# A change to a kernel

A Trainium2 kernel in Tile. Each change is traced through the code before it is run; then its result is given, and at the end why.

## The inputs

From the reference program:

~~~python
D_MODEL = 1024
BATCH = 1
SEQ = 2048
DEPTH = 1
HG_HEADS = 8
HG_DK = 128
HG_DV = D_MODEL // HG_HEADS
HG_CHUNK = 64
RET_HEADS = 8
RET_DV = D_MODEL // RET_HEADS
RET_DK = RET_DV // 2
RET_CHUNK = 128
ROPE_BASE = 10000.0
EPS = 1e-6
HG_Q = HG_HEADS * HG_DK
HG_V = HG_HEADS * HG_DV
RET_Q = RET_HEADS * RET_DK
RET_V = RET_HEADS * RET_DV
SPLITS = [HG_Q, HG_Q, HG_V, HG_V, RET_Q, RET_Q, RET_V, RET_V, D_MODEL, D_MODEL]
D_IN = sum(SPLITS)
kernel_name = "hybrid_hgrn2_retention_gated_block"
_drawn_inputs = setup_inputs
def setup_inputs(seed: int = 0) -> dict:
    key = jax.random.key(seed)
    ks = jax.random.split(key, 12)
    f32 = jnp.float32
    x = jax.random.normal(ks[0], (BATCH, SEQ, D_MODEL), f32)
    c = jax.random.normal(ks[1], (BATCH, D_MODEL), f32)
    norm_g = 1.0 + 0.05 * jax.random.normal(ks[2], (DEPTH, D_MODEL), f32)
    w_ada = 0.5 * D_MODEL ** -0.5 * jax.random.normal(ks[3], (DEPTH, D_MODEL, 3 * D_MODEL), f32)
    b_ada = 0.02 * jax.random.normal(ks[4], (DEPTH, 3 * D_MODEL), f32)
    w_in = D_MODEL ** -0.5 * jax.random.normal(ks[5], (DEPTH, D_MODEL, D_IN), f32)
    hg_lb_logits = 0.5 * jax.random.normal(ks[6], (DEPTH + 1, HG_Q), f32)
    hg_norm_g = 1.0 + 0.05 * jax.random.normal(ks[7], (DEPTH, HG_V), f32)
    ret_norm_g = 1.0 + 0.05 * jax.random.normal(ks[8], (DEPTH, RET_V), f32)
    w_out = D_MODEL ** -0.5 * jax.random.normal(ks[9], (DEPTH, D_MODEL, D_MODEL), f32)
    final_g = 1.0 + 0.05 * jax.random.normal(ks[10], (D_MODEL,), f32)
    return {"x": x, "c": c, "norm_g": norm_g, "w_ada": w_ada, "b_ada": b_ada,
            "w_in": w_in, "hg_lb_logits": hg_lb_logits, "hg_norm_g": hg_norm_g,
            "ret_norm_g": ret_norm_g, "w_out": w_out, "final_g": final_g}
def setup_inputs(seed=0):
    import zlib
    import numpy as np
    out = dict(_drawn_inputs(seed))
    spreads = {}
    factors = {'norm_g': 4.096, 'b_ada': 3.833, 'hg_lb_logits': 8.0, 'hg_norm_g': 8.0, 'ret_norm_g': 8.0}
    for name, (base, spread) in spreads.items():
        noise = np.random.default_rng([zlib.crc32(name.encode()), seed]).standard_normal(out[name].shape)
        drawn = base * np.exp(spread * noise) if base else spread * noise
        out[name] = __import__('jax').numpy.asarray(drawn.astype(out[name].dtype))
    for name, factor in factors.items():
        out[name] = (out[name] * factor).astype(out[name].dtype)
    return out
~~~

## The kernel

This version passes the check below. Parts that the changes do not touch are left out, as marked.

~~~python
from contextlib import ExitStack, contextmanager
from itertools import chain
import concourse.bass as bass
import concourse.tile as tile
from concourse import mybir
from concourse.masks import make_identity
from concourse._compat import with_exitstack
F32 = mybir.dt.float32
F32R = mybir.dt.float32r
I32 = mybir.dt.int32
U8 = mybir.dt.uint8
AF = mybir.ActivationFunctionType
ALU = mybir.AluOpType
AX = mybir.AxisListType
PSUM = bass.MemoryType.PSUM
DRAM = bass.MemoryType.DRAM
EPS = 1e-6
D = 1024
L = 2048
P = 128
KT = D // P
H = 8
NP = H // 2
SB = 1024
NSB = L // SB
BLK = 512
NBLK = SB // BLK
CH = SB // P
NQP = 4
NV = 8
NRAW = 2
RING = 9
NGA = 6
GAP = 9.0
NPD = 3
LAG = 4
@with_exitstack
def tile_hybrid(ctx: ExitStack, tc: tile.TileContext, a: dict, out: bass.AP):
    nc = tc.nc
    V, S, G = nc.vector, nc.scalar, nc.gpsimd
    class InOrder:
        def __init__(self):
            self.on = False
        def matmul(self, **kw):
            made = nc.tensor.matmul(**kw)
            return tc.keep_in_program_order(made) if self.on else made
        def transpose(self, **kw):
            made = nc.tensor.transpose(**kw)
            return tc.keep_in_program_order(made) if self.on else made
    PE = InOrder()
    cpool = ctx.enter_context(tc.tile_pool(name="cpool", bufs=1))
    hpool = ctx.enter_context(tc.tile_pool(name="hpool", bufs=1))
    wpool = ctx.enter_context(tc.tile_pool(name="wpool", bufs=1))
    upool = ctx.enter_context(tc.tile_pool(name="upool", bufs=1))
    dpool = ctx.enter_context(tc.tile_pool(name="dpool", bufs=1, space=DRAM))
    pp = ctx.enter_context(tc.tile_pool(name="pp", bufs=1, space=PSUM))
    def dense_ps(name):
        return pp.tile([P, 512], F32, name=name, tag="pd", bufs=NPD)
    small = {"o": 2, "lv": 1}
    def small_ps(name, tag):
        return pp.tile([P, 512], F32, name=name, tag=tag, bufs=small[tag])
    def const(name, shape, src, dt=F32):
        t = cpool.tile(shape, dt, name=name, tag=name)
        nc.sync.dma_start(out=t, in_=src)
        return t
    lates = []
    def const_(name, shape, src, dt=F32):
        t = cpool.tile(shape, dt, name=name, tag=name)
        lates.append((t, src))
        return t
    def late_consts():
        m32 = upool.tile([P, 512], I32, name="m32", tag="sg", bufs=3)
        nc.sync.dma_start(out=m32[:, 0:66], in_=a["msk"])
        G.tensor_copy(
            out=msk, in_=m32[:, 0:64].rearrange("p (l t) -> p l t", l=4).unsqueeze(2).broadcast_to([P, 4, 16, 16])
        )
        G.tensor_copy(out=dmsk, in_=m32[:, 64:66].unsqueeze(1).broadcast_to([P, 16, 2]))
        for t, src in lates:
            nc.sync.dma_start(out=t, in_=src)
    ident = cpool.tile([P, P], F32, name="ident", tag="ident")
    make_identity(nc, ident)
    mhalf = cpool.tile([P, 1], F32, name="mhalf", tag="mhalf")
    V.memset(mhalf, -0.5)
    ones = cpool.tile([P, P], F32, name="ones", tag="ones")
# ... lines 85 to 87 left out
    def rstd_of(dst, ss, width, n, eps=None):
        if eps is None:
            G.tensor_scalar(out=ss, in0=ss, scalar1=1.0 / n, scalar2=EPS, op0=ALU.mult, op1=ALU.add)
        else:
            V.scalar_tensor_tensor(out=ss, in0=ss, scalar=1.0 / n, in1=eps, op0=ALU.mult, op1=ALU.add)
        G.tensor_tensor(out=dst, in0=ss, in1=mhalf.broadcast_to([P, width]), op=ALU.pow)
    lbt = cpool.tile([P, 4 * H], F32, name="lbt", tag="lbt")
    lb = cpool.tile([P, H], F32, name="lb", tag="lb")
    omlb = cpool.tile([P, H], F32, name="omlb", tag="omlb")
# ... lines 97 to 104 left out
    sc = cpool.tile([P, KT], F32, name="sc", tag="sc")
# ... lines 106 to 112 left out
    def ada_load(kt):
        for i in range(2):
            if kt % 2 or not kt:
                was[kt, i] = hpool.tile([P, D], F32, name=f"wa{kt}_{i}", tag="h1", bufs=8)
            elif i == 0:
                both = upool.tile([P, 2049], F32, name=f"wa{kt}", tag="k", bufs=1)
                was[kt, 0], was[kt, 1] = both[:, 0:D], both[:, D : 2 * D]
            nc.sync.dma_start(out=was[kt, i], in_=a["w_ada"][kt, i])
    def ada_row_of_c():
        scb = hpool.tile([P, D], F32, name="scb", tag="h1", bufs=8)
        dgs = upool.tile([P, 2049], F32, name="dgs", tag="k", bufs=1)
        for i in range(2):
            dg = dgs[:, i * 512 : (i + 1) * 512]
            for k4 in range(4):
                kt = 4 * i + k4
                V.tensor_scalar(
                    out=dg[:, k4 * P : (k4 + 1) * P], in0=ident, scalar1=sc[:, kt : kt + 1], scalar2=None, op0=ALU.mult
                )
            ps = dense_ps(f"scp{i}")
            PE.matmul(out=ps, lhsT=ones, rhs=dg, start=True, stop=True)
            V.tensor_copy(out=scb[:, i * 512 : (i + 1) * 512], in_=ps)
        return scb
    def ada(kt, scb):
        m = cpool.tile([P, 2], F32, name=f"modp{kt}", tag=f"modp{kt}")
        for i in range(2):
            w = was[kt, i]
            V.tensor_tensor_reduce(
                out=w, in0=w, in1=scb, scale=1.0, scalar=bad[:, i * KT + kt : i * KT + kt + 1], op0=ALU.mult, op1=ALU.add,
                accum_out=m[:, i : i + 1],
            )
        V.tensor_tensor(out=m[:, 1:2], in0=m[:, 1:2], in1=ng[:, kt : kt + 1], op=ALU.mult)
        modp[kt], amul[kt] = m[:, 0:1], m[:, 1:2]
    def ada_row(j):
        acc = upool.tile([P, 512], F32, name=f"acc{j}", tag="qk", bufs=2)
        bg_ = upool.tile([P, 512], F32, name=f"gate{j}", tag="tr", bufs=3)
        nc.sync.dma_start(out=bg_, in_=a["bgate"][:, j * 512 : (j + 1) * 512].broadcast_to([P, 512]))
        for k2 in range(KT // 2):
            w = wpool.tile([P, 2, 512], F32, name=f"wg{j}_{k2}", tag="raw", bufs=NRAW)
            nc.sync.dma_start(out=w, in_=a["w_gate"][j, 2 * k2 : 2 * k2 + 2].rearrange("k p n -> p k n"))
            for i in range(2):
                kt = 2 * k2 + i
                if kt == 0:
                    V.tensor_scalar(out=acc, in0=w[:, i, :], scalar1=sc[:, 0:1], scalar2=None, op0=ALU.mult)
                else:
                    V.scalar_tensor_tensor(
                        out=acc, in0=w[:, i, :], scalar=sc[:, kt : kt + 1], in1=acc, op0=ALU.mult, op1=ALU.add
                    )
            yield
        for _ in range(3):
            yield
        ps = small_ps(f"gps{j}", "lv")
        PE.matmul(out=ps, lhsT=ones, rhs=acc, start=True, stop=True)
# ... lines 165 to 167 left out
    msk = cpool.tile([P, 4, 16, 16], U8, name="msk", tag="msk")
    dmsk = cpool.tile([P, 16, 2], U8, name="dmsk", tag="dmsk")
# ... lines 170 to 172 left out
    af = cpool.tile([P, 16, P], F32, name="af", tag="af")
    G.memset(af, 0.0)
    ad = cpool.tile([P, 16, 32], F32, name="ad", tag="ad")
    G.memset(ad, 0.0)
    state = [cpool.tile([P, P], F32, name=f"st{h}", tag=f"st{h}") for h in range(H)]
    rstate = [cpool.tile([P, P], F32, name=f"rs{p}", tag=f"rs{p}") for p in range(NP)]
    mT_dram = dpool.tile([H, P, L], F32, name="mT_dram", tag="mT_dram")
    class Background:
        def __init__(self):
            self.lanes = []
            self.side = []
            self.late = []
            self.since = 0.0
            self.beat = 0.0
            self.bursts = 0
            self.now = 0.0
            self.posts = []
            self.hold = None
        def burst(self):
            if self.hold is None:
                return self.one_burst()
            with tc.issue_after(self.hold):
                return self.one_burst()
# ... lines 196 to 213 left out
        def merges(self):
            for m in list(self.late):
                if m():
                    self.late.remove(m)
        def post(self, wait, fn):
            self.posts.append((self.now + wait, fn))
        def deliver(self, all_=False):
            for x in list(self.posts):
                if all_ or x[0] <= self.now:
                    self.posts.remove(x)
                    x[1]()
        def aside(self):
            done = False
            for g in list(self.side):
                try:
                    done = not next(g) or done
                except StopIteration:
                    self.side.remove(g)
                    done = True
            return done
        def tick(self, w):
            self.since += w
            self.beat += w
            self.now += w
            self.deliver()
            if self.beat >= 4.0:
                self.beat = 0.0
                self.aside()
            if self.since >= GAP:
                if self.burst():
                    self.since = 0.0
        def force(self):
            self.since = 0.0
            posted = len(self.posts) > 0
            self.deliver(True)
            return self.burst() | self.aside() | posted
        def drain(self):
            while self.force():
                pass
    bg = Background()
    held = {}
    def take(tag, cap):
        while held.get(tag, 0) >= cap:
            if not bg.force():
                raise RuntimeError(f"no {tag} is freed")
        held[tag] = held.get(tag, 0) + 1
    def give(tag, n=1):
        held[tag] -= n
    hts = {}
    def load_x(t, n=2, nm="xn"):
        halves = {}
        for i in range(2):
            for tt in range(t, t + n):
                halves[tt, i] = upool.tile([P, 512], F32, name=f"{nm}{tt}_{i}", tag="v", bufs=NV)
                nc.sync.dma_start(out=halves[tt, i], in_=a["x"][tt * P : (tt + 1) * P, i * 512 : (i + 1) * 512])
        return [[halves[tt, i] for i in range(2)] for tt in range(t, t + n)]
    def load_x2(t, xt):
        nc.sync.dma_start(out=xt, in_=a["x"][t * P : (t + 1) * P, :])
        return [xt[:, 0:512], xt[:, 512:1024]]
    def x_rstd(t, xt, nm, both=False):
        ss = upool.tile([P, 2], F32, name=f"xss{nm}", tag="ss", bufs=4)
        for i in range(2):
            sq = upool.tile([P, 512], F32, name=f"sq{nm}_{i}", tag=("sg", "tr")[both and i], bufs=3)
            if both and i:
                V.tensor_tensor_reduce(
                    out=sq, in0=xt[i], in1=xt[i], scale=1.0, scalar=0.0, op0=ALU.mult, op1=ALU.add,
                    accum_out=ss[:, i : i + 1],
                )
            else:
                S.activation(out=sq, in_=xt[i], func=AF.Square, accum_out=ss[:, i : i + 1])
        r = upool.tile([P, 2], F32, name=f"xr{nm}", tag="rr", bufs=4)
        V.tensor_tensor(out=r[:, 0:1], in0=ss[:, 0:1], in1=ss[:, 1:2], op=ALU.add)
        rstd_of(r[:, 0:1], r[:, 0:1], 1, D)
        return r[:, 0:1]
    def pair_h(nm, i):
        t = hpool.tile([P, 2, 512], F32R, name=nm, tag=f"h{i}", bufs=8)
        return t[:, 0, :], t[:, 1, :]
    def split_h(b, kt, pre, part=None):
        if part:
            hi, lo = hts[b, kt]
        else:
            hi, lo = hts[b, kt] = pair_h(f"h{b}_{kt}", b % 2)
        sl = slice(0, 512) if part is None else slice(part, part + 256)
        n = sl.stop - sl.start
        hi, lo = hi[:, sl], lo[:, sl]
        h32 = upool.tile([P, 512], F32, name=f"h32_{b}_{kt}_{sl.start}", tag="sg", bufs=3)[:, 0:n]
        S.activation(out=h32, in_=pre[:, 0:n], func=AF.Identity, scale=amul[kt], bias=modp[kt])
        S.activation(out=hi, in_=h32, func=AF.Copy)
        return V.tensor_tensor(out=lo, in0=h32, in1=hi, op=ALU.subtract)
    def first_tr(t0, xs, kt):
        ps = small_ps(f"xps{t0}_{kt}", "lv" if t0 else "o")
        for n, t in enumerate(range(t0, t0 + (2 if t0 else 4))):
            PE.transpose(
                out=ps[:, n * P : (n + 1) * P], in_=xs[t][kt // 4][:, (kt % 4) * P : (kt % 4 + 1) * P], identity=ident
            )
        return ps
    rbs = {}
    def block_r(b):
        rb = upool.tile([P, 512], F32, name=f"rb{b}", tag="qk", bufs=2)
        for t in range(4):
            xt = []
            for i in range(2):
                xt.append(upool.tile([P, 512], F32, name=f"xt{b}_{t}_{i}", tag="tr", bufs=3))
                nc.sync.dma_start(out=xt[i], in_=a["x"][(4 * b + t) * P : (4 * b + t + 1) * P, i * 512 : (i + 1) * 512])
            yield
            r = x_rstd(t, xt, f"b{b}_{t}")
            dg = upool.tile([P, P], F32, name=f"dgr{b}_{t}", tag="dgr", bufs=1)
            G.tensor_scalar(out=dg, in0=ident, scalar1=r, scalar2=None, op0=ALU.mult)
            yield
            yield
            yield
            ps = small_ps(f"rb{b}_{t}", "lv")
            PE.matmul(out=ps[:, 0:P], lhsT=ones, rhs=dg, start=True, stop=True)
            S.activation(out=rb[:, t * P : (t + 1) * P], in_=ps[:, 0:P], func=AF.Copy)
        rbs[b] = rb
    def block_h(b):
        xs = {}
        def load(kt):
            take("v", NV)
            xs[kt] = upool.tile([P, 512], F32, name=f"xT{b}_{kt}", tag="v", bufs=NV)
            nc.sync.dma_start(out=xs[kt], in_=a["x_t"][kt, :, b * BLK : (b + 1) * BLK])
        load(0)
        load(1)
        for kt in range(KT):
            while b not in rbs:
                yield True
            x = xs[kt]
            V.tensor_tensor(out=x, in0=x, in1=rbs[b], op=ALU.mult)
            give("v")
            split_h(b, kt, x)
            if kt + 2 < KT:
                load(kt + 2)
            yield
    wseq = []
    for sb in range(NSB):
        for p in range(NP):
            made = [(("a", sb, p), a["w_a"][p])]
            if p % 2 == 0:
                made.append((("b", sb, p), a["w_b"][p : p + 2]))
            made.insert(0 if sb == p == 0 else len(made), (("c", sb, p), a["w_c"][p]))
            wseq += made
            wseq.append((("d", sb, 2 * p), a["w_d"][2 * p]))
            wseq.append((("d", sb, 2 * p + 1), a["w_d"][2 * p + 1]))
    class Ring:
        def __init__(self):
            self.pairs = [(g, k2) for g in range(len(wseq)) for k2 in range(KT // 2)]
            self.raws = {}
            self.tiles = {}
            self.nraw = 0
            self.nsplit = 0
            self.nfree = 0
            self.ahead = NRAW
            self.lasts = []
        def load(self, upto):
            while self.nraw < min(upto, len(self.pairs)):
                g, k2 = self.pairs[self.nraw]
                key, src = wseq[g]
                w = wpool.tile([P, 2, 512], F32, name=f"w{key[0]}{g}_{k2}", tag="raw", bufs=NRAW)
                if key[0] == "b":
                    for j in range(2):
                        nc.sync.dma_start(out=w[:, :, j * 256 : (j + 1) * 256], in_=src[j, k2])
                else:
                    nc.sync.dma_start(out=w, in_=src[k2])
                self.raws[self.nraw] = w
                self.nraw += 1
        def pump(self, limit=RING):
            while self.nsplit < min(self.nfree + limit, KT * len(wseq)):
                i = self.nsplit
                key = wseq[i // KT][0]
                self.load(i // 2 + 1)
                w = self.raws[i // 2][:, i % 2, :]
                hi = wpool.tile([P, 512], F32R, name=f"wh{key[0]}{i}", tag="whi", bufs=RING)
                lo = wpool.tile([P, 512], F32R, name=f"wl{key[0]}{i}", tag="wlo", bufs=RING)
# ... lines 387 to 389 left out
                self.nsplit += 1
                self.load(self.nsplit // 2 + self.ahead)
        def release(self):
            self.nfree += 1
            self.pump()
    ring = Ring()
    def mm3(ps, lh, rh, first, last):
        PE.matmul(out=ps, lhsT=lh[0], rhs=rh[0], start=first, stop=False)
        PE.matmul(out=ps, lhsT=lh[0], rhs=rh[1], start=False, stop=False)
        return PE.matmul(out=ps, lhsT=lh[1], rhs=rh[0], start=False, stop=last)
    def group_tok(sb, key, c, nm):
        ps = dense_ps(f"{nm}_{sb * CH + c}")
        for kt in range(KT):
            tok_step(sb, key, c, ps, kt)
        return ps
    def group_two(sb, key, c, nm):
        pss = [dense_ps(f"{nm}_{sb * CH + c + i}") for i in range(2)]
        for kt in range(KT):
            for i in range(2):
                tok_step(sb, key, c + i, pss[i], kt)
        return pss
    def group_toks(sb, key, nm, c0=0, hook=None):
        for c in range(c0, CH - 2):
            yield c, group_tok(sb, key, c, nm)
        if hook:
            hook()
        yield from zip((CH - 2, CH - 1), group_two(sb, key, CH - 2, nm))
    def tok_step(sb, key, c, ps, kt):
        hh = hts[sb * NBLK + c // 4, kt]
        t = c % 4
        mm3(
            ps, (hh[0][:, t * P : (t + 1) * P], hh[1][:, t * P : (t + 1) * P]), ring.tiles[key, kt], kt == 0, kt == KT - 1
        )
        if c == CH - 1:
            ring.release()
        bg.tick(1.0)
    def group_ch(b, key, j, nm, last=False):
        ps = dense_ps(nm)
        for kt in range(KT):
            ws = ring.tiles[key, kt]
            mm3(
                ps,
# ... lines 432 to 436 left out
            if last:
                ring.release()
            bg.tick(1.0)
        return ps
    hdone, rdone = {}, {}
    us = {}
    NU = 2 * NBLK
    def unit_f(h, b, i, psf, f, k):
        sg = upool.tile([P, 512], F32, name=f"sgf{h}_{b}", tag="sg", bufs=3)
        S.activation(out=sg, in_=psf, func=AF.Sigmoid)
        if i == 0:
            V.memset(f[:, :, 512:513], 1.0)
        V.tensor_scalar(
            out=f[:, i, 0:512], in0=sg, scalar1=omlb[:, h : h + 1], scalar2=lb[:, h : h + 1], op0=ALU.mult, op1=ALU.add
        )
        V.tensor_scalar(
            out=k[:, i * 512 : (i + 1) * 512], in0=f[:, i, 0:512], scalar1=-1.0, scalar2=1.0, op0=ALU.mult, op1=ALU.add
        )
    def unit_q(h, b, i, psq, q):
        sg = upool.tile([P, 512], F32, name=f"sgq{h}_{b}", tag="sg", bufs=3)
        S.activation(out=sg, in_=psq, func=AF.Sigmoid)
        V.tensor_tensor(out=q[:, i * 512 : (i + 1) * 512], in0=psq, in1=sg, op=ALU.mult)
    def tree(p, sb, f, k, q):
        nm = f"{p}_{sb}"
        NC = 4 * NU
        f0 = upool.tile([P, NU], F32, name=f"f0{nm}", tag="f0", bufs=2)
# ... lines 463 to 466 left out
        qk0 = upool.tile([P, 32 * NU], F32, name=f"qk0{nm}", tag="qk0", bufs=1)
# ... lines 468 to 472 left out
        for li in range(7):
            m = 1 << li
            yield
            ps = small_ps(f"lv{nm}_{m}", "lv")
            qm, km = (z.rearrange("p (n two m) -> p n two m", two=2, m=m) for z in (q, kk))
# ... lines 478 to 484 left out
            if m < 16:
                for c in range(NC):
                    for u in range(4):
# ... lines 488 to 494 left out
                        )
            else:
                nr = 64 // m
                for n in range(NC * nr):
                    c, r0 = (n // nr, n % nr * 2 * m) if m < 64 else (n // 2, n % 2 * 64)
                    PE.matmul(
                        out=ps[r0 : r0 + m, c * m : (c + 1) * m], lhsT=km[:, n, 0, :], rhs=qm[:, n, 1, :],
                        start=True, stop=True,
                    )
            nb = 512 // (2 * m)
            t_cur = f[:, :, 1:513] if m == 1 else f[:, :, 0 : 2 * nb]
            tv = t_cur.rearrange("p j (n two) -> p j n two", two=2)
            qv = q.rearrange("p (j n two m) -> p j n two m", j=NU, two=2, m=m)[:, :, :, 1, :]
            kv = kk if m >= 16 else k[:, 1 : NU * 512 + 1]
            kv = kv.rearrange("p (j n two m) -> p j n two m", j=NU, two=2, m=m)[:, :, :, 0, :]
            V.tensor_tensor(out=qv, in0=qv, in1=tv[:, :, :, 0:1].broadcast_to([P, NU, nb, m]), op=ALU.mult)
# ... lines 511 to 526 left out
            elif m == 64:
                for u in range(2):
# ... lines 529 to 531 left out
                    )
            else:
                for r0 in range(0, P, 2 * m):
                    S.activation(
# ... lines 536 to 541 left out
        tl = upool.tile([P, NC], F32, name=f"tl{nm}", tag="tl", bufs=2)
# ... lines 543 to 546 left out
        for bb in range(NBLK):
            V.transpose(out=ff[:, bb * 1024 : (bb + 1) * 1024], in_=kk[:, bb * 1024 : (bb + 1) * 1024])
            dk = dpool.tile([P, 1024], F32, name=f"dk{nm}_{bb}", tag="dk", bufs=2 * NBLK)
            def fetch(bb=bb, dk=dk):
                for j in range(4):
                    nc.sync.dma_start(
                        out=placed[32 * j : 32 * j + 32, 8 * bb : 8 * bb + 8, :].rearrange("r c (i t) -> r c i t", i=4),
                        in_=dk.rearrange("(i r) (c j t) -> j r c i t", i=4, c=8, j=4)[j],
                    )
                age[bb] = bg.now
            def store(bb=bb, dk=dk, fetch=fetch):
                nc.sync.dma_start(out=dk, in_=ff[:, bb * 1024 : (bb + 1) * 1024])
                if bb == NBLK - 1:
                    give("f")
                bg.post(4.0, fetch)
            bg.post(5.0 + 2.0 * bb, store)
        for bb in range(NBLK):
            while bb not in age or bg.now < age[bb] + (9.0 if p or sb else 14.0):
                yield True
            us[p, sb * NBLK + bb] = (q, kk, tl, f0)
            yield
    def normed(pos, v, off, nm, gn, eps=None):
        ss = upool.tile([P, 2], F32, name=f"ss{nm}", tag="ss", bufs=4)
        rr = upool.tile([P, 2], F32, name=f"rr{nm}", tag="rr", bufs=4)
        junk = upool.tile([P, P], F32, name=f"jk{nm}", tag="jk", bufs=1)
        for i in range(2):
            S.activation(out=junk, in_=pos[i], func=AF.Square, accum_out=ss[:, i : i + 1])
        rstd_of(rr, ss, 2, P, eps)
        for i in range(2):
            V.scalar_tensor_tensor(
                out=v[:, off + i * P : off + (i + 1) * P], in0=pos[i], scalar=rr[:, i : i + 1],
                in1=gn[:, i * P : (i + 1) * P], op0=ALU.mult, op1=ALU.mult,
            )
    def hgrn_out(p, b0, vs, gn):
        scaled = set()
        def scale(b):
            if b and (p, b) in us and b not in scaled:
                for j in range(2):
                    st = state[2 * p + j]
                    V.tensor_scalar(out=st, in0=st, scalar1=us[p, b][3][:, b % NBLK * 2 + j : b % NBLK * 2 + j + 1], scalar2=None, op0=ALU.mult)
                scaled.add(b)
        for b in range(b0, b0 + NBLK):
            while (p, b) not in us:
                yield True
            if b and b not in scaled:
                scale(b)
                yield
            q, ktok, tl, f0 = us[p, b]
            for cc in range(4):
                gc = 4 * b + cc
                last = gc == L // P - 1
                while gc % CH >= len(vs):
                    yield True
                v = vs[gc % CH]
                po = small_ps(f"poh{p}_{gc}", "o" if rdone.get((p, b0 // NBLK * CH + CH - 1)) else "lv")
                for j in range(2):
                    c16 = 8 * (b % NBLK) + 4 * j + cc
# ... lines 604 to 611 left out
                if not last:
                    for j in range(2):
                        st, c16 = state[2 * p + j], 8 * (b % NBLK) + 4 * j + cc
                        x = po[:, (2 + j) * P : (3 + j) * P]
                        if gc == 0:
                            V.tensor_copy(out=st, in_=x)
                        else:
                            V.scalar_tensor_tensor(
                                out=st, in0=st, scalar=tl[:, c16 : c16 + 1], in1=x, op0=ALU.mult, op1=ALU.add
# ... lines 621 to 623 left out
                if cc == 3:
                    if b == b0 + NBLK - 1:
                        give("q")
                        give("k")
                    else:
                        scale(b + 1)
                yield
    sent_qk, turned_qk, rot = {}, {}, {}
    def rotate_products(p, gc, ps):
        nm = f"{p}_{gc}"
        qk = upool.tile([P, 512], F32, name=f"qk{nm}", tag="qk", bufs=2)
        tr = upool.tile([P, 512], F32, name=f"tr{nm}", tag="tr", bufs=3)
# ... lines 636 to 644 left out
    def rotate(p, gc, qk, tr):
# ... lines 646 to 651 left out
        kz = upool.tile([P, 256], F32, name=f"kz{nm}", tag="kz", bufs=3)
# ... lines 653 to 659 left out
        dm = dpool.tile([512, P], F32, name=f"qkT{nm}", tag="qkT", bufs=2 * CH)
        dz = dpool.tile([P, 256], F32, name=f"kz{nm}", tag="kzd", bufs=2 * CH)
        def send():
            for i in range(4):
                nc.sync.dma_start(
                    out=dm[:, 32 * i : 32 * i + 32].rearrange("(j a) t -> a j t", a=32),
                    in_=tr[32 * i : 32 * i + 32].rearrange("a (j t) -> a j t", t=32),
                )
            nc.sync.dma_start(out=dz, in_=kz)
            for w in range(2):
                sent_qk[p + w, gc] = (dm[256 * w : 256 * w + 256], dz[:, P * w : P * w + P])
                turned_qk[p + w, gc] = bg.now
        bg.post(4.0, send)
    def retention(p, sb, vs, gn, dT, go):
# ... lines 674 to 677 left out
        def fetch(n):
            g = g0 + n
            dm, dz = sent_qk[p, g]
            qks[n] = upool.tile([P, 2, P], F32, name=f"rqk{p}_{g}", tag="rqk", bufs=NQP)
            kzs[n] = upool.tile([P, P], F32, name=f"rkz{p}_{g}", tag="rkz", bufs=NQP)
            nc.sync.dma_start(out=qks[n], in_=dm.rearrange("(s p) t -> p s t", s=2))
            nc.sync.dma_start(out=kzs[n], in_=dz)
            age[n] = bg.now
        n = nf = 0
        while n <= CH:
            while nf < CH and nf <= n + 2 and turned_qk.get((p, g0 + nf), bg.now) < bg.now - 5.0:
                fetch(nf)
                nf += 1
            if not go or n > len(vs) or (n < CH and (n not in age or bg.now < age[n] + 6.0)):
                yield True
                continue
            m, g = n - 1, g0 + n - 1
            last = g == L // P - 1
            pt = pp.tile([P, 2, 512], F32, name=f"rt{p}_{g0 + n}", tag="rt", bufs=1)
# ... lines 697 to 709 left out
            if n < CH:
                scms[n] = upool.tile([P, 2, P], F32, name=f"scm{p}_{g0 + n}", tag="scm", bufs=2)
                V.tensor_tensor(out=scms[n], in0=pt[:, :, 0:P], in1=dT.rearrange("p (j t) -> p j t", j=2), op=ALU.mult)
            if n:
                if g == 0:
                    V.tensor_copy(out=rstate[p], in_=x)
                elif not last:
                    V.scalar_tensor_tensor(
                        out=rstate[p], in0=rstate[p], scalar=gC[:, p : p + 1], in1=x, op0=ALU.mult, op1=ALU.add
                    )
                yield "mid"
                for j in range(2):
                    PE.matmul(out=pos[j], lhsT=scms[m][:, j], rhs=vb[j], start=g == 0, stop=True)
                normed(pos, vs[m], 2 * P, f"r{p}_{g}", gn, epsx[:, h0 : h0 + 2])
                rdone[p, g] = True
            n += 1
            yield
    def gates(h, gc, ps):
        nm = f"{h}_{gc}"
        sg = upool.tile([P, 512], F32, name=f"sgg{nm}", tag="sg", bufs=3)
        S.activation(out=sg, in_=ps, func=AF.Sigmoid)
        take("ga", NGA)
        ga = upool.tile([P, 256], F32, name=f"ga{nm}", tag="ga", bufs=NGA)
        V.tensor_tensor(out=ga, in0=ps[:, 0:256], in1=sg[:, 0:256], op=ALU.mult)
        V.tensor_tensor(out=ga, in0=ga, in1=sg[:, 256:512], op=ALU.mult)
        return ga
    def merge(h, gc, ga, v):
        j = h % 2
        if not (hdone.get((h // 2, gc)) and rdone.get((h // 2, gc))):
            return False
        ov = v.rearrange("p (g j e) -> p g j e", g=2, j=2)[:, :, j, :]
# ... lines 741 to 746 left out
        def store():
            for i in range(4):
                t0 = gc * P + 32 * i
                nc.sync.dma_start(
                    out=mT_dram[h, :, t0 : t0 + 32].rearrange("(j a) t -> a j t", a=32),
                    in_=ga[32 * i : 32 * i + 32, P : 2 * P].rearrange("a (j t) -> a j t", t=32),
                )
            give("ga")
        bg.post(3.0, store)
        return True
    def do_pair(sb, p, hook):
        h0 = 2 * p
        vs = []
        def keep_v(c, ps):
            take("v", NV)
            v = upool.tile([P, 512], F32, name=f"v{p}_{sb * CH + c}", tag="v", bufs=NV)
            S.activation(out=v, in_=ps, func=AF.Copy)
            vs.append(v)
        go = []
        def start_ret():
            dT = upool.tile([P, 256], F32, name=f"dT{sb}_{p}", tag="dT", bufs=1)
            nc.sync.dma_start(out=dT, in_=a["dT"][:, h0 * P : (h0 + 2) * P])
            gn = upool.tile([P, 256], F32, name=f"gr{sb}_{p}", tag="gn1", bufs=1)
            nc.sync.dma_start(out=gn, in_=a["gn"][1, p : p + 1, :].broadcast_to([P, 256]))
            bg.lanes.insert(0, retention(p, sb, vs, gn, dT, go))
        def start_hgrn():
            gn = upool.tile([P, 256], F32, name=f"gh{sb}_{p}", tag="gn0", bufs=1)
            nc.sync.dma_start(out=gn, in_=a["gn"][0, p : p + 1, :].broadcast_to([P, 256]))
            bg.lanes.append(hgrn_out(p, sb * NBLK, vs, gn))
        def do_a(hook_last=None):
            for tag in "fkq":
                take(tag, 1)
            f = upool.tile([P, NU, 513], F32, name=f"f{p}_{sb}", tag="f", bufs=1)
            k = upool.tile([P, NU * 512 + 1], F32, name=f"k{p}_{sb}", tag="k", bufs=1)
            q = upool.tile([P, NU * 512], F32, name=f"q{p}_{sb}", tag="q", bufs=1)
            for bb in range(NBLK):
                b = sb * NBLK + bb
                for j in range(2):
                    h, i = h0 + j, 2 * bb + j
                    if hook_last and i == 2 * NBLK - 1:
                        hook_last()
                    unit_f(h, b, i, group_ch(b, ("a", sb, p), 2 * j, f"gf{h}_{b}"), f, k)
                    hook("a", 2 * i)
                    unit_q(h, b, i, group_ch(b, ("a", sb, p), 2 * j + 1, f"gq{h}_{b}", bb == NBLK - 1 and j == 1), q)
                    hook("a", 2 * i + 1)
            return tree(p, sb, f, k, q)
        def do_b(hook_last):
            if p % 2 == 0:
                made = []
                for c, ps in group_toks(sb, ("b", sb, p), f"gr{p}", 0, hook_last):
                    with tc.issue_after(ring.lasts[-3]):
                        made.append((p, sb * CH + c, *rotate_products(p, sb * CH + c, ps)))
                    if c != CH - 2:
                        with tc.issue_after(ring.lasts[-1]):
                            for m in made:
                                rotate(*m)
                        made = []
        def do_c():
            for c, ps in group_toks(sb, ("c", sb, p), f"gv{p}", len(vs)):
                keep_v(c, ps)
        if sb == 0 and p == 0:
            for pss in startup():
                for ps in pss:
                    keep_v(len(vs), ps)
        if p == 0:
            for nm in ("cos", "sin"):
                rot[nm] = upool.tile([P, 256], F32, name=f"{nm}{sb}", tag=nm, bufs=1)
                nc.sync.dma_start(out=rot[nm], in_=a[nm][:, sb * 256 : (sb + 1) * 256])
        if sb == 0 and p == 0:
            bg.lanes.append(do_a())
            bg.since = GAP - 4.0
            start_hgrn()
            do_b(start_ret)
            go.append(True)
            bg.since = GAP - 12.0
        else:
            made = do_a(start_ret if p % 2 else None)
            next(made)
            do_b(start_ret)
            bg.lanes.append(made)
            start_hgrn()
            go.append(True)
            bg.since = GAP - (8.0 if p % 2 else 12.0)
            do_c()
        for j in range(2):
            h = h0 + j
            for c, ps in group_toks(sb, ("d", sb, h), f"gg{h}"):
                gc = sb * CH + c
                ga = gates(h, gc, ps)
                bg.late.append(lambda h=h, gc=gc, ga=ga, c=c: merge(h, gc, ga, vs[c]))
                bg.merges()
                hook(f"g{j}", c)
    def steps(gen, n):
        for _ in range(n):
            if next(gen, None):
                raise RuntimeError("not ready")
    wod = {}
    def load_wo(nh):
        for k2 in range(KT // 2):
            w = wpool.tile([P, 2, 512], F32, name=f"wr{k2}_{nh}", tag="raw", bufs=NRAW)
            nc.sync.dma_start(out=w, in_=a["w_o"][k2, nh])
            for i in range(2):
                hi, lo = pair_h(f"wo{k2}_{nh}_{i}", nh)
                S.activation(out=hi, in_=w[:, i, :], func=AF.Copy)
                V.tensor_tensor(out=lo, in0=w[:, i, :], in1=hi, op=ALU.subtract)
                wod[2 * k2 + i, nh] = (hi, lo)
            yield
    mts = {}
    def out_m(t):
        mts[t] = []
        if t == 0:
            take("k", 1)
            pro["mr"] = upool.tile([P, 2049], F32, name="mr", tag="k", bufs=1)
        both = pro["mr"][:, t % 2 * 1024 : t % 2 * 1024 + 1024]
        for q4 in range(2):
            mr = both[:, q4 * 512 : (q4 + 1) * 512]
            nc.sync.dma_start(
                out=mr.rearrange("p (k t) -> p k t", t=P),
                in_=mT_dram[4 * q4 : 4 * q4 + 4, :, t * P : (t + 1) * P].rearrange("k p t -> p k t"),
            )
            hi = wpool.tile([P, 512], F32R, name=f"mh{t}_{q4}", tag="whi", bufs=RING)
            lo = wpool.tile([P, 512], F32R, name=f"ml{t}_{q4}", tag="wlo", bufs=RING)
            S.activation(out=hi, in_=mr, func=AF.Copy)
            V.tensor_tensor(out=lo, in0=mr, in1=hi, op=ALU.subtract)
            mts[t].append((hi, lo))
    pro = {}
    def hook(sb, p, g, c):
        if g == "a" and p == 0 and c < 4 and sb:
            if c == 0:
                pro["h"] = block_h(2 * sb + 1)
                while 2 * sb + 1 not in rbs:
                    bg.force()
            steps(pro["h"], 2)
        if g == "g0" and p == NP - 1 and sb + 1 < NSB and c == 0:
            bg.side.append(block_r(2 * sb + 2))
        if g == "g1" and p == NP - 1 and sb + 1 < NSB:
            if c == 0:
                bg.side.append(block_r(2 * sb + 3))
            if c == 3:
                pro["h"] = block_h(2 * sb + 2)
                while 2 * sb + 2 not in rbs:
                    bg.force()
            if c > 2:
                steps(pro["h"], (3, 3, 2, 0, 0)[c - 3])
        if g == "g1" and p == NP - 1 and sb == NSB - 1:
            if c == 0:
                pro["a"] = chain(ada_row(0), ada_row(1))
            steps(pro["a"], (4, 2, 3, 3)[c] if c < 4 else 1)
            if c == 3:
                pro["w"] = load_wo(0)
            if c > 3:
                steps(pro["w"], 1)
            if c == 6:
                out_m(0)
    @contextmanager
    def behind():
        traced = nc.cur_bb.bb.instructions
        with ExitStack() as order:
            for e in (mybir.EngineType.Activation, mybir.EngineType.DVE, mybir.EngineType.PE, mybir.EngineType.Pool):
                before = next((i for i in reversed(traced) if i.engine == e), None)
                if before is not None:
                    order.enter_context(tc.issue_after(before))
            yield
    def tile_steps(cs, pss, kt):
        wh, wl = ring.tiles[("c", 0, 0), kt]
        for n in range(3):
            for c in cs:
                hi, lo = (z[:, c % 4 * P : (c % 4 + 1) * P] for z in hts[c // 4, kt])
                PE.matmul(
                    out=pss[c], lhsT=(hi, hi, lo)[n], rhs=(wh, wl, wh)[n], start=n == 0 and kt == 0, stop=n == 2 and kt == KT - 1
                )
    def startup():
        xq = upool.tile([P, 2048], F32, name="xq", tag="q", bufs=1)
        xf = upool.tile([P, 2052], F32, name="xf", tag="f", bufs=1)
        at = [(xq, xf)[t // 2][:, t % 2 * 1024 : t % 2 * 1024 + 1024] for t in range(4)]
        xs = [load_x2(t, at[t]) for t in range(2)]
        ring.ahead = 1
        ada_load(0)
        xs += [load_x2(t, at[t]) for t in range(2, 4)]
        ring.load(1)
        ada_load(1)
        PE.on = True
        with behind():
            scb = ada_row_of_c()
        ada_load(2)
        xs += load_x(4)
        ring.load(2)
        ada_load(3)
        rs, tr = {}, {}
        def scale(t, i):
            S.activation(out=xs[t][i], in_=xs[t][i], func=AF.Copy, scale=rs[t])
        with behind():
            for t in range(4):
                rs[t] = x_rstd(t, xs[t], f"f{t}", True)
                scale(t, 0)
                if t == 1:
                    ada(0, scb)
            tr[0, 0] = first_tr(0, xs, 0)
            ring.pump(1)
            split_h(0, 0, tr[0, 0])
            ada(1, scb)
        pss = [dense_ps(f"gv0_{c}") for c in range(3)]
        pss.append(small_ps("gv0_3", "o"))
        two = pp.tile([P, 2, 512], F32, name="gv0_45", tag="rt", bufs=1)
        pss += [two[:, 0, :], two[:, 1, :]]
        for s in range(KT + LAG):
            k1 = s - LAG
            if s + 4 < KT:
                ada_load(s + 4)
            if s == KT - 1:
                xl = upool.tile([P, 2048], F32, name="xl", tag="q", bufs=1)
                xs += [load_x2(6 + i, xl[:, i * 1024 : i * 1024 + 1024]) for i in range(2)]
            with behind():
                if s + 1 < KT:
                    tr[0, s + 1] = first_tr(0, xs, s + 1)
                if -1 <= k1 < KT - 1:
                    tr[4, k1 + 1] = first_tr(4, xs, k1 + 1)
                if s < KT:
                    tile_steps(range(4), pss, s)
                if k1 >= 0:
                    tile_steps((4, 5), pss, k1)
            with behind():
                if s + 2 < KT:
                    ada(s + 2, scb)
                if s + 1 < KT:
                    ring.pump(s + 2)
                    split_h(0, s + 1, tr[0, s + 1])
                if -1 <= k1 < KT - 1:
                    split_h(1, k1 + 1, tr[4, k1 + 1], 0)
                if s < 2:
                    scale(2 * s, 1)
                    scale(2 * s + 1, 1)
                if s in (1, KT):
                    for t in range(4, 6) if s == 1 else range(6, 8):
                        rs[t] = x_rstd(t, xs[t], f"f{t}")
                if s in (2, KT + 1):
                    for t in range(4, 6) if s == 2 else range(6, 8):
                        scale(t, 0)
                        scale(t, 1)
            if s == KT - 1:
                yield pss[0:4]
        ring.ahead = NRAW
        tr[6, 0] = first_tr(6, xs, 0)
        with behind():
            split_h(1, 0, tr[6, 0], 256)
        yield pss[4:6]
        pss += [dense_ps(f"gv0_{c}") for c in (6, 7)]
        for kt in range(KT):
            if kt + 1 < KT:
                tr[6, kt + 1] = first_tr(6, xs, kt + 1)
                with behind():
                    split_h(1, kt + 1, tr[6, kt + 1], 256)
            tile_steps((6, 7), pss, kt)
            ring.release()
            bg.tick(2.0)
        with behind():
            late_consts()
        yield pss[6:8]
    for sb in range(NSB):
        for p in range(NP):
            do_pair(sb, p, lambda g, c: hook(sb, p, g, c))
    for _ in pro["a"]:
        pass
    pro["w"] = load_wo(1)
    fg = []
    fgs = upool.tile([P, 2052], F32, name="fgs", tag="f", bufs=1)
    for j in range(2):
        t = fgs[:, j * 512 : (j + 1) * 512]
        nc.sync.dma_start(out=t, in_=a["fg"][:, j * 512 : (j + 1) * 512].broadcast_to([P, 512]))
        fg.append(t)
    xts, sss = {}, {}
    def out_half(t, nh):
        if nh == 0:
            take("v", NV)
            take("v", NV)
            xts[t] = load_x(t, 1, "xo")[0]
            sss[t] = upool.tile([P, 2], F32, name=f"oss{t}", tag="ss", bufs=4)
        xt, ss = xts[t], sss[t]
        ps = dense_ps(f"ops{t}_{nh}")
        for kt in range(KT):
            hi, lo = mts[t][kt // 4]
            s0 = (kt % 4) * P
            mm3(ps, (hi[:, s0 : s0 + P], lo[:, s0 : s0 + P]), wod[kt, nh], kt == 0, kt == KT - 1)
            bg.tick(1.0)
        yt = upool.tile([P, 512], F32, name=f"y{t}_{nh}", tag="sg", bufs=3)
        V.tensor_tensor(out=yt, in0=ps, in1=gate[nh], op=ALU.mult)
        V.tensor_tensor(out=xt[nh], in0=xt[nh], in1=yt, op=ALU.add)
        S.activation(out=yt, in_=xt[nh], func=AF.Square, accum_out=ss[:, nh : nh + 1])
        if nh == 0:
            return
        r = upool.tile([P, 2], F32, name=f"or{t}", tag="rr", bufs=4)
        V.tensor_tensor(out=r[:, 0:1], in0=ss[:, 0:1], in1=ss[:, 1:2], op=ALU.add)
        rstd_of(r[:, 0:1], r[:, 0:1], 1, D)
        for i in range(2):
            V.scalar_tensor_tensor(out=xt[i], in0=xt[i], scalar=r[:, 0:1], in1=fg[i], op0=ALU.mult, op1=ALU.mult)
            nc.sync.dma_start(out=out[t * P : (t + 1) * P, i * 512 : (i + 1) * 512], in_=xt[i])
        give("v", 2)
    order = [(t, nh) for nh in range(2) for t in range(3)] + [(t, nh) for t in range(3, L // P) for nh in range(2)]
    for t, nh in order:
        while len(mts) < min(t + 3, L // P):
            if len(mts) == CH:
                bg.drain()
            out_m(len(mts))
        out_half(t, nh)
        if t < 2 and nh == 0:
            steps(pro["w"], 2)
    bg.drain()
def _constants():
    import numpy as np
    f = np.float32
    inv = (f(1.0) / np.power(f(10000.0), np.linspace(0.0, 1.0, 32, dtype=f))).astype(f)
    ang = (np.arange(L, dtype=f)[:, None] * inv[None, :]).astype(f).astype(np.float64)
    cos, sin = np.cos(ang).astype(f), np.sin(ang).astype(f)
    cos_t = cos.reshape(16, P, 32).transpose(1, 0, 2).reshape(P, 512)
    sin_t = sin.reshape(16, P, 32).transpose(1, 0, 2).reshape(P, 512)
    lg = np.log(1.0 - np.exp2(-5.0 - np.arange(H, dtype=np.float64)))
    idx = np.arange(P, dtype=np.float64)
    rel = idx[None, :] - idx[:, None]
    xi = np.exp(lg[:, None] * (idx + 1.0))
    dT = np.where(rel >= 0, 0.125 / xi[:, :, None], 0.0)
    dT = dT.transpose(1, 0, 2).reshape(P, H * P)
    epsx = (EPS / xi**2).T
    zeta = (np.exp(lg[:, None] * (P - 1.0 - idx)) * 0.125).T
    gC = np.repeat(np.exp(lg * P).reshape(NP, 2), 64, axis=1).T
    msk = []
    s = np.arange(P)[:, None] % 32
    for m in (1, 2, 4, 8):
        j = np.arange(16)
        t = ((j // m) * 2 * m + m + j % m)[None, :]
        a0 = t - t % (2 * m)
        msk.append(((s > a0) & (s <= a0 + m)) | ((s == a0) & (a0 % 16 == 0)))
    msk.append(s == np.array([[0, 16]]))
    c = {"cos": cos_t, "sin": sin_t, "dT": dT, "epsx": epsx, "zeta": zeta, "gC": gC}
    c = {k: np.ascontiguousarray(v.astype(f)) for k, v in c.items()}
    c["msk"] = np.ascontiguousarray(np.concatenate(msk, 1).astype(np.int32))
    return c
def _layout(x, c, norm_g, w_ada, b_ada, w_in, hg_lb_logits, hg_norm_g, ret_norm_g, w_out, final_g):
    import numpy as np
    def cols(o, n):
        return np.arange(o, o + n)
    w = np.asarray(w_in)[0]
    def tiles(idx, n):
        return w[:, idx].reshape(KT // 2, 2, P, n).transpose(0, 2, 1, 3)
    wa, wb, wc, wd = [], [], [], []
    for p in range(NP):
        h = (2 * p, 2 * p + 1)
        wa.append(tiles(np.concatenate([cols(o + P * j, P) for j in h for o in (1024, 0)]), 512))
        wb.append(tiles(np.concatenate([cols(o + 64 * j, 64) for o in (4096, 4608) for j in h]), 256))
        wc.append(tiles(np.concatenate([cols(o + P * j, P) for o in (2048, 5120) for j in h]), 512))
    for j in range(H):
        wd.append(tiles(np.concatenate([cols(o + P * j, P) for o in (3072, 6144, 7168, 8192)]), 512))
    def per_part(v):
        return np.asarray(v).reshape(-1, P).T
    b = np.asarray(b_ada)[0]
    wm = np.asarray(w_ada)[0].reshape(KT, P, 3, D)
    d = {
        "x": np.asarray(x)[0],
        "x_t": np.asarray(x)[0].T.reshape(KT, P, L),
        "c_t": per_part(c),
        "ng_t": per_part(norm_g),
        "bada_t": per_part(b[: 2 * D]),
        "bgate": b[None, 2 * D :],
        "w_ada": wm[:, :, :2, :].reshape(D, 2, KT, P).transpose(2, 1, 3, 0),
        "w_gate": wm[:, :, 2, :].reshape(KT, P, 2, 512).transpose(2, 0, 1, 3),
        "lb_t": per_part(hg_lb_logits),
        "w_a": np.stack(wa),
        "w_b": np.stack(wb),
        "w_c": np.stack(wc),
        "w_d": np.stack(wd),
        "w_o": np.asarray(w_out)[0].reshape(KT // 2, 2, P, 2, 512).transpose(0, 3, 2, 1, 4),
        "gn": np.stack([np.asarray(hg_norm_g).reshape(NP, 2 * P), np.asarray(ret_norm_g).reshape(NP, 2 * P)]),
        "fg": np.asarray(final_g)[None, :],
    }
    return {k: np.ascontiguousarray(v) for k, v in d.items()}
def kernel(**inputs):
    import concourse.bacc as _bacc
    import concourse.tile as _tile
    from concourse import mybir as _mybir
    from concourse.bass_utils import run_bass_kernel_spmd as _run
    arrays = {**_layout(**inputs), **_constants()}
    nc = _bacc.Bacc("TRN2", target_bir_lowering=False, num_devices=1)
    feeds, args = {}, {}
    for name, arr in arrays.items():
        feeds[f"in_{name}_dram"] = arr
        args[name] = nc.dram_tensor(f"in_{name}_dram", arr.shape, _mybir.dt.from_np(arr.dtype), kind="ExternalInput").ap()
    out = nc.dram_tensor("out_0_dram", (L, D), _mybir.dt.float32, kind="ExternalOutput").ap()
    with _tile.TileContext(nc) as tc:
        tile_hybrid(tc, args, out)
    r = _run(nc, [feeds], core_ids=[0])
    return r.results[0]["out_0_dram"].reshape(1, L, D)
~~~

## The check

Each version is built for the chip and then run in the instruction-level simulator with its race detector on. The run must end, and the outputs must be finite and agree with the reference within bounds. A version can fail by a data race, a semaphore race, a deadlock, NaN or inf, wrong values, a read of memory that it has not written, or a refusal by the build. The simulator fills memory that was never written with NaN and refuses most reads of bytes that still belong to an earlier tile. Tile gives a tile its slot at its first write; tiles of one tag take their slots in the order in which the code first writes them, while other ready work may be reordered; a deadlock over slots is found when the kernel is built.

## Change 1, to the kernel above

~~~diff
--- before.py
+++ after.py
@@ -929,8 +929,8 @@
         with behind():
             scb = ada_row_of_c()
         ada_load(2)
+        ring.load(2)
         xs += load_x(4)
-        ring.load(2)
         ada_load(3)
         rs, tr = {}, {}
         def scale(t, i):
@@ -953,16 +953,15 @@
             k1 = s - LAG
             if s + 4 < KT:
                 ada_load(s + 4)
-            if s == KT - 1:
-                xl = upool.tile([P, 2048], F32, name="xl", tag="q", bufs=1)
-                xs += [load_x2(6 + i, xl[:, i * 1024 : i * 1024 + 1024]) for i in range(2)]
+            if s == 1:
+                xs += load_x(6)
             with behind():
                 if s + 1 < KT:
                     tr[0, s + 1] = first_tr(0, xs, s + 1)
+                if s < KT:
+                    tile_steps(range(4), pss, s)
                 if -1 <= k1 < KT - 1:
                     tr[4, k1 + 1] = first_tr(4, xs, k1 + 1)
-                if s < KT:
-                    tile_steps(range(4), pss, s)
                 if k1 >= 0:
                     tile_steps((4, 5), pss, k1)
             with behind():
@@ -976,20 +975,17 @@
                 if s < 2:
                     scale(2 * s, 1)
                     scale(2 * s + 1, 1)
-                if s in (1, KT):
-                    for t in range(4, 6) if s == 1 else range(6, 8):
-                        rs[t] = x_rstd(t, xs[t], f"f{t}")
-                if s in (2, KT + 1):
-                    for t in range(4, 6) if s == 2 else range(6, 8):
-                        scale(t, 0)
-                        scale(t, 1)
-            if s == KT - 1:
+                for t in {1: (4, 5), 4: (6,), 5: (7,)}.get(s, ()):
+                    rs[t] = x_rstd(t, xs[t], f"f{t}")
+                for t in {2: (4, 5), 5: (6,), 6: (7,)}.get(s, ()):
+                    scale(t, 0)
+                    scale(t, 1)
+            if s == KT + LAG - 2:
                 yield pss[0:4]
         ring.ahead = NRAW
         tr[6, 0] = first_tr(6, xs, 0)
         with behind():
             split_h(1, 0, tr[6, 0], 256)
-        yield pss[4:6]
         pss += [dense_ps(f"gv0_{c}") for c in (6, 7)]
         for kt in range(KT):
             if kt + 1 < KT:
@@ -999,6 +995,8 @@
             tile_steps((6, 7), pss, kt)
             ring.release()
             bg.tick(2.0)
+            if kt == KT // 2:
+                yield pss[4:6]
         with behind():
             late_consts()
         yield pss[6:8]
~~~

### Trace

1. The hunks, in order.
   - Hunk 1: `ring.load(2)` moves ahead of `xs += load_x(4)`. Tags `raw` (2 slots) and `v` (8 slots), sync queue.
   - Hunk 2a: `xl` (tag `q`, at `s == KT - 1`) is removed, and `xs += load_x(6)` appears at `s == 1`, giving four more `v` tiles.
   - Hunk 2b: `tile_steps(range(4), pss, s)` goes ahead of `first_tr(4, xs, k1 + 1)` on the tensor queue. Banks `pd`, `o`, `lv`.
   - Hunk 3a: statistics and scaling of token tiles 6 and 7 move from s = 8, 9 to s = 4, 5, 6. Tags `sg`, `ss`, `rr`.
   - Hunk 3b: `yield pss[0:4]` moves from s = 7 to `s == KT + LAG - 2`.
   - Hunk 3c and hunk 4: `yield pss[4:6]` moves from before the last loop to its trip `kt == KT // 2`.

2. Hunk 1. `ring.load(1)` has loaded pair 0 and `ring.load(2)` loads pair 1, so two `raw` tiles fill `NRAW = 2` slots and neither waits. `load_x(4)` writes `xn4_0, xn5_0, xn4_1, xn5_1` into four empty `v` slots. No slot wait is possible on either side of the swap, and the data are unchanged.

3. Hunk 2a, indices. Before s = 1, `xs` holds entries 0 to 3 from `load_x2` and 4, 5 from `load_x(4)`. `load_x(6)` returns two lists, so entries 6 and 7 exist from s = 1. Each entry is two [P, 512] tiles, and `first_tr` indexes `xs[t][kt // 4][:, (kt % 4) * P : ...]`, which fits. Names `xn6_0` to `xn7_1` do not collide with `xn4_*` or the later `xo*`. The source is rows 768 to 1023 of `a["x"]`, as with `load_x2(6)` and `load_x2(7)`.

4. Slots of `v`. The first-write order is now xn4_0, xn5_0, xn4_1, xn5_1, xn6_0, xn7_0, xn6_1, xn7_1: exactly 8 tiles for `NV = 8`. The next writer is `keep_v`. Does v0 to v3 need a slot whose last reader comes later in the code? Its slots come from xn4 and xn5. Their last reader is `first_tr(4, xs, 7)`, emitted when k1 + 1 = 7, that is k1 = 6, s = 10. The yield is at s = 8 + 4 - 2 = 10, at the end of that trip. All four tiles have their final reader traced before v0 is written. A yield left at s = 7 would have come before readers for kt 5 to 7, which is what the moved yield avoids.

5. v4 and v5. They need xn6_0 and xn7_0, read by `first_tr(6, xs, kt)` for kt 0 to 3 only. Kt 0 is emitted before the last loop and kt 3 in trip kt = 2. The yield runs at the end of trip kt = 4, where kt 5 has already been emitted. The slots are free. v6 and v7 need xn6_1 and xn7_1, whose last reader `first_tr(6, xs, 7)` is in trip kt = 6, and `yield pss[6:8]` comes after the loop. The count in `take("v", NV)` reaches only 8, since `load_x` takes nothing: the eighth call sees 7 < 8 and forces nothing.

6. Could ScalarE copies into v0 to v3 sit in front of something that their slots wait for? v3 may need xn5_1, hence `first_tr(4, xs, 7)`, hence `lv` freed by `split_h(1, 6, ...)`, traced at s = 9. That split precedes `keep_v` in the code. The split traced at s = 10 also precedes it, and the next ScalarE work behind `keep_v` is `split_h(1, 0, tr[6, 0], 256)`, which no xn4 or xn5 reader needs. At kt = 4, v4 waits on transposes whose splits were all traced earlier. No cycle forms.

7. PSUM and the late yields. `gv0_0..2` hold all three `pd` banks and `gv0_3` one of two `o` banks until s = 10. Who asks for them between s = 7 and s = 10? `first_tr(0, ...)` uses `o` only up to s = 6; `first_tr(4, ...)` uses `lv`; `tile_steps((4, 5), ...)` uses the `rt` tile. `dense_ps` for gv0_6 and gv0_7 is first written in `tile_steps((6, 7), pss, kt)`, after the copies out of `pss[0:4]`. So no bank is demanded early.

8. `gv0_45` in `rt` gets its last product at s = 11 (k1 = 7) and is read at kt = 4 of the last loop. The next `rt` writer is `retention`, whose lane starts in `do_b`, later. The order of yielded groups is 0:4, 4:6, 6:8, so `vs[c]` still lines up with c. Neither yield stands inside a `with behind()` block, so no `issue_after` context is left open across a yield.

9. Hunk 2b. With transposes of tiles 4 and 5 after the first four tiles' products, does any product miss its input? `tile_steps((4, 5), pss, k1)` at s = 4 needs `split_h(1, 0, tr[4, 0], 0)`, traced at s = 3. At s = 11 it needs kt 7, split at s = 10. `first_tr(4, xs, 0)` at s = 3 needs scaled tiles 4 and 5, scaled at s = 2. The `lv` bank for kt = j + 1 waits for the split of j, one trip earlier. The accumulation groups lie in separate banks, and PSUM clearing reaches only the bank written, as the Trainium skill's "PSUM — Partial Sum Buffer" states, so the swap does not disturb a sum.

10. Hunk 3a. `rr` has 4 slots. Tiles 0 to 3 hold them; `scale(0, 1)` and `scale(1, 1)` at s = 0, then `scale(2, 1)` and `scale(3, 1)` at s = 1, are the last readers. At s = 1 tiles 4 and 5 take slots freed by 0 and 1. At s = 4 tile 6 takes a slot freed by 2; at s = 5 tile 7 takes one freed by 3. `scale` for 6 runs at s = 5 after its statistic at s = 4; for 7, at s = 6 after s = 5. Each statistic reads both raw halves before `scale` overwrites them, and both come before `first_tr(6, xs, 0)`. `x_rstd` with `both` false writes its junk into `sg`, where nothing reads it back, so slots turn over.

11. Could the new DMA at s = 1 be stuck on the sync queue? Ahead of it stand `ada_load(4)`, waiting for `ada(2)` to free tag `k`, and `ada_load(5)`, whose second half needs a `wa0` slot freed by `ada(0)`. Neither `ada` call reads x tiles 6 or 7. The wait ends on VectorE work independent of the new load.

12. Removing `xl`. Tag `q` now passes from `xq` straight to the pair's `q` tile. The last read of `xq` is `first_tr(0, xs, 7)` at s = 6, ahead of `do_a`. Space is unchanged: no tag grows in slots or tile size.

13. `pump` is partly left out; its printed bounds on `nsplit` are untouched, and `ring.release()` still runs eight times in the last loop. `one_burst` is left out as well; no lane has been added when `bg.tick(2.0)` runs here.

14. Weighing. The riskiest new access is v0 to v3 written into slots of xn4 and xn5 now that `v` is full. It is closed by `if s == KT + LAG - 2:`, which falls in the trip that emits `first_tr(4, xs, 7)`. The v4 and v5 writes are closed by `if kt == KT // 2:`. No fault was found; the forecast is that the version passes.

Verdict before the run: it passes the check (chance of passing: 90 in 100).

### Result

The version passed the check.

## Why change 1 passed

A near version deadlocked:

~~~text
DeadlockException: Deadlock detected!
Tile dT0_1_3125 (needed by I-3126, InstDMACopy from kernel.py::768) is waiting for a slot of tag 'dT' of pool 'upool' (bufs=1); all of that tag's slots are held by dT0_0_1640.
Tile gr0_1_3127 (needed by I-3128, InstDMACopy from kernel.py::770) is waiting for a slot of tag 'gn1' of pool 'upool' (bufs=1); all of that tag's slots are held by gr0_0_1642.
Tile gh0_1_3243 (needed by I-3244, InstDMACopy from kernel.py::774) is waiting for a slot of tag 'gn0' of pool 'upool' (bufs=1); all of that tag's slots are held by gh0_0_1103.
[cut]
~~~

From that version to this one:

~~~diff
--- before.py
+++ after.py
@@ -987,5 +987,4 @@
         with behind():
             split_h(1, 0, tr[6, 0], 256)
-        yield pss[4:6]
         pss += [dense_ps(f"gv0_{c}") for c in (6, 7)]
         for kt in range(KT):
@@ -997,4 +996,6 @@
             ring.release()
             bg.tick(2.0)
+            if kt == KT // 2:
+                yield pss[4:6]
         with behind():
             late_consts()
~~~

The weakest place is the write of v4 and v5. `load_x(6)` now makes xn6 and xn7 fill `v`, so after v0 to v3 take the slots of xn4 and xn5, v4 and v5 need those of xn6_0 and xn7_0. Their last reader is `first_tr(6, xs, 3)`, traced in trip kt = 2. The line `if kt == KT // 2:` puts the copies at the end of trip kt = 4, after that reader and the splits it needs.

The near version yielded `pss[4:6]` before the loop. The v5 copy was then the latest ScalarE instruction traced, and `with behind():` orders `split_h(1, 1, ...)` after it. The copies waited for `first_tr(6, xs, 3)`. That chain needs `first_tr(6, xs, 2)`, which needs the single `lv` bank that this split frees: a cycle. The rule comes from the code, `issue_after(before)` with `NV = 8` and `"lv": 1`.

The printed message shows only pair 1's dT0_1, gr0_1 and gh0_1 waiting behind pair 0's tiles. Likely these are downstream, since pair 0's lanes need `vs`; the `v` wait would be in the cut part. In the kernel before the change the early yield was safe, because tiles 6 and 7 lay in `xl`, tag `q`.

On a chip. No chip run of this version is shown, and a pass in the simulator leaves that open.

The trace in hindsight. The forecast was right. Steps 4 to 6 decided it: they place the last readers of xn4 and xn5 at s = 10 and of xn6_0 and xn7_0 in trip kt = 2, and find no cycle through `lv`. Step 6 tested the ScalarE order that broke the near version, but did not name the edge from `issue_after`; step 8 saw `behind()` only as a context that might stay open. Step 13 rested in part on the left-out `pump` and `one_burst`, and the pass settles that doubt for the simulator. Step 14 ranked v0 to v3 first, while the near version broke at the v4 and v5 copies.

To carry over. When tiles move into a fully used tag, trace each later writer of that tag against the last reader of the slot it takes, and include explicit ordering edges such as `issue_after` that make work this reader needs wait behind the writer.
